# A change to a kernel

A Trainium2 kernel in raw Bass. Each change is traced through the code before it is run; then its result is given, and at the end why.

## The inputs

From the reference program:

~~~python
D_MODEL = 1024
BATCH = 1
SEQ = 1024
DEPTH = 2
N_A = max(1, DEPTH // 2)
N_B = DEPTH - N_A
D_CONV = D_MODEL
CONV_K = 3
N_HEADS = 16
HEAD_DIM = D_MODEL // N_HEADS
D_ATTN = N_HEADS * HEAD_DIM
Q_BLOCK = 128
EPS = 1e-6
DEPTH_2 = 1
CHUNK = 64
POOL_WINDOWS = (2, 4, 8, 16)
N_POOL_GROUPS = len(POOL_WINDOWS)
POOL_GROUP_DIM = D_MODEL // 8
POOL_DIM = N_POOL_GROUPS * POOL_GROUP_DIM
N_HEADS_2 = 8
HEAD_DIM_2 = D_MODEL // 16
V_HEAD_DIM = 2 * HEAD_DIM_2
QK_DIM = N_HEADS_2 * 2 * HEAD_DIM_2
V_DIM = N_HEADS_2 * V_HEAD_DIM
IN_DIM = POOL_DIM + 2 * QK_DIM + V_DIM
D_FF = 4 * D_MODEL
N_BRANCHES = 2
_drawn_inputs = setup_inputs
def setup_inputs(seed=0):
    out = dict(first_inputs(seed))
    for name, value in second_inputs(seed + 1).items():
        if name != "x":
            out[name + "_2"] = value
    return out
def setup_inputs(seed=0):
    import zlib
    import numpy as np
    out = dict(_drawn_inputs(seed))
    spreads = {}
    factors = {'a_mod_b': 3.24,
     'a_norm_g': 3.092,
     'kv_mod_b': 8.0,
     'kv_norm_g': 8.0,
     'b_mod_b': 7.354,
     'b_norm_g': 8.0,
     'g_k_2': 3.519,
     'g_sub_2': 2.973,
     'b_gate_2': 8.0,
     'pool_scale_2': 3.918}
    for name, (base, spread) in spreads.items():
        noise = np.random.default_rng([zlib.crc32(name.encode()), seed]).standard_normal(out[name].shape)
        drawn = base * np.exp(spread * noise) if base else spread * noise
        out[name] = __import__('jax').numpy.asarray(drawn.astype(out[name].dtype))
    for name, factor in factors.items():
        out[name] = (out[name] * factor).astype(out[name].dtype)
    return out
~~~

## The kernel

This version passes the check below. Parts that the changes do not touch are left out, as marked.

~~~python
from contextlib import ExitStack
import numpy as np
import concourse.bass as bass
from concourse import mybir
F32 = mybir.dt.float32
F32R = mybir.dt.float32r
ALU = mybir.AluOpType
ACT = mybir.ActivationFunctionType
AX_X = mybir.AxisListType.X
ds = bass.ds
P = 128
D = 1024
S = 1024
KT = D // P
ST = S // P
HALF = 512
DFF = 4 * D
FFQ = DFF // D
# ... lines 19 to 25 left out
C_BOUT = C_QZ + 2 * KT
C_POOL = C_BOUT + KT
# ... lines 28 to 36 left out
C_WO = C_AB + KT
C_FF = C_WO + KT
N_CHUNKS = C_FF + FFQ * 2 * KT
DOWN = FFQ * KT
UPS = DFF // (2 * P)
# ... lines 42 to 55 left out
PADW = 16
# ... lines 57 to 60 left out
USED = {}
_at = (1, 1, 1)
for _name, *_k in _USES:
    USED[_name] = _at
# ... lines 65 to 74 left out
class Links:
    def __init__(self, eng, sem):
        self.eng, self.sem, self.n = eng, sem, 0
# ... lines 78 to 80 left out
    def end(self, rounds):
# ... lines 82 to 102 left out
B_FIRST = ((0, 0, 0, 0, 0), (0, 4, 2, 0, 0), (0, 4, 2, 0, 0), (0, 4, 2, 0, 0),
           (0, 4, 2, 0, 0), (0, 9, 3, 0, 0), (0, 10, 2, 0, 4), (0, 18, 2, 0, 0))
B_FIRST_HALF = {4: 1, 6: 2, 7: 3}
# ... lines 106 to 111 stand in the diff
          (0, 6, 2, 0, 0), (0, 6, 2, 0, 0), (0, 6, 2, 0, 0), (0, 0, 0, 0, 0))
B_LAST_HALF = {3: 0, 6: 1}
NB = 2 * NG
# ... lines 115 to 124 left out
def block_kernel(nc, xt, cb, vecs, consts, mods, wst, out):
    with ExitStack() as ctx:
        def sem(name):
            return ctx.enter_context(nc.semaphore(name))
        at = [nc.sbuf_base]
        def place(name, cols, dt=F32, where=at):
# ... lines 131 to 135 left out
        X_AT = at[0]
        X = place("X", KT * S)
        at[0] = (at[0] + 127) // 128 * 128
        HH = place("HH", KT * S, F32R)
        HL_AT = at[0]
        HL = place("HL", KT * S, F32R)
        WR0 = place("WR0", D)
        WR0_AT = at[0] - 4 * D
        WH = [place(f"WH{i}", D, F32R) for i in range(2)]
        WH_AT = [at[0] - 8 * D, at[0] - 4 * D]
        WL = [place(f"WL{i}", D, F32R) for i in range(2)]
        WL_AT = [at[0] - 8 * D, at[0] - 4 * D]
        VEC = place("VEC", NV)
        at[0] = (at[0] + 127) // 128 * 128
        MOD_AT = at[0]
        MOD = place("MOD", N_MODS)
        COEF = place("COEF", 4 * KT + 32)
# ... lines 153 to 159 left out
        SM = place("SM", 16)
# ... lines 161 to 167 left out
        TMP, TMP_AT = [], []
# ... lines 169 to 178 left out
        XSQ = nc.alloc_sbuf_tensor_at("XSQ", [P, KT * S], F32, offset=HL_AT)
# ... lines 180 to 182 left out
        GH = place("GH", KT * S, F32R)
        GL = place("GL", KT * S, F32R)
# ... lines 185 to 204 left out
        XAT = (X_AT + 127) // 128 * 128
        def kt_at(base, k):
            return base + 4 * S * k
# ... lines 208 to 212 left out
        STG = {name: [nc.alloc_sbuf_tensor_at(f"STG{name}{i}", [P, S], F32, offset=at + 4 * S * n)
# ... lines 214 to 227 left out
        def at_bytes(name, offset, cols, dt=F32):
            return nc.alloc_sbuf_tensor_at(name, [P, cols], dt, offset=offset)
        U_RAW = [[kt_at(XAT, 4 * i + m) for m in range(2)] for i in range(2)]
        U_RAW = [[at_bytes(f"uRAW{i}{m}", a, D) for m, a in enumerate(pair)] for i, pair in enumerate(U_RAW)]
# ... lines 232 to 238 stand in the diff
        UC = [at_bytes(f"uC{i}", kt_at(XAT, 6 + i), S) for i in range(2)]
        UQ = [at_bytes(f"uQ{i}", TMP_AT[1 + 2 * i], S) for i in range(2)]
        r = [MOD_AT]
        dBD = place("dBD", P, F32, r)
        PS = ctx.enter_context(nc.psum_tensor("PS", [P, 8 * HALF], F32))
        PAIR = [PS[:, p * S:(p + 1) * S] for p in range(4)]
        OSUM = (S + HALF, 2 * S + HALF)
        OSUM_LAST = (2 * S, 2 * S + HALF)
        TB = 3 * S
        OB = 3 * S + HALF
        def scratch(name):
# ... lines 250 to 256 stand in the diff
        def turned_blocks(n, base=TB):
            return PS[:, base:base + n * P].rearrange("p (k q) -> p k q", q=P)
        def turn_bank(t, h, g):
# ... lines 260 to 267 left out
        def kt(t, i):
            return t[:, i * S:(i + 1) * S] if isinstance(i, int) else t[:, ds(i * S, S)]
# ... lines 270 to 273 left out
        def up_bank(i):
            return PS[:, U_BANK[i] * HALF:(U_BANK[i] + 1) * HALF]
        def right(i, kp, low=False, plain=False):
            t = (HLF, GLF)[kp // 2] if plain else ((HH, GH), (HL, GL))[low][kp // 2]
            return t[:, i * S + kp % 2 * HALF:i * S + (kp % 2 + 1) * HALF]
        def scaled_x(c):
            return kt(((HHF, HLF), (GHF, GLF))[c >= 6][c % 2], KT - 1)
        def scaled_half(kp, i, j):
            return scaled_x(2 * kp + i)[:, j * HALF:(j + 1) * HALF]
        P1C, U2 = (kt(GHF, KT - 1)[:, j * HALF:(j + 1) * HALF] for j in range(2))
# ... lines 284 to 297 stand in the diff
        ld_k = [sem(f"ld_k{i}") for i in range(KT)]
        ld_mod = [sem(f"ld_mod{i}") for i in range(2)]
        mod_done = sem("mod_done")
        ld_w1 = sem("ld_w1")
        sq_pair = sem("sq_pair")
        ld_w = sem("ld_w")
        w_hi = sem("w_hi")
        w_lo = sem("w_lo")
        chunk_done = sem("chunk_done")
        free = [sem(f"free{p}") for p in range(3)]
# ... lines 308 to 388 left out
        d_st = sem("d_st")
        ab_ld = [sem(f"ab_ld{i}") for i in range(2)]
        ab_m = sem("ab_m")
# ... lines 392 to 399 stand in the diff
        r_lo = sem("r_lo")
        wo_read = sem("wo_read")
        ss_half = sem("ss_half")
        ld_up = [sem(f"ld_up{i}") for i in range(2)]
        up_s = sem("up_s")
        up_hi = sem("up_hi")
        up_lo = sem("up_lo")
        up_p = sem("up_p")
        up_c = sem("up_c")
# ... lines 409 to 418 stand in the diff
        x_new = sem("x_new")
        block = ctx.enter_context(nc.Block())
        @block.sync
        def _(sp):
            def load_w(c, at=None):
                sp.wait_ge(w_lo, c)
                sp.dma_start(WR0[:, :], row(wst, c if at is None else at)).then_inc(ld_w, 16)
            def load_moved(c):
                if isinstance(c, int) and C_GA2 <= c < C_AB:
# ... lines 428 to 583 left out
            for n in range(KT):
# ... lines 585 to 587 left out
                if n < KT - 1:
                    load_w(C_AB + 3 + n)
                sp.dma_start(kt(X, n), x_d[n]).then_inc(ld_xr, 16)
            def load_up(n):
                for m in range(2):
# ... lines 593 to 677 stand in the diff
                for l, rr, a, z in ((lh, RH, start, False), (lh, RL, False, False), (ll, RH, False, stop)):
                    for q in (0, HALF):
                        last = pe.matmul(PS[:, dst0 + q:dst0 + q + HALF], l, rr[:, k * S + q:k * S + q + HALF],
                                         start=a, stop=z)
                return last
            def step(c, slot, pair, RH, RL, k, nk=KT, read=None):
                if k == 0:
                    pe.wait_ge(w_hi, c + 1)
                    pe.wait_ge(w_lo, c + 1)
# ... lines 687 to 1103 left out
            def up_pair(n):
                for i in range(7):
                    pe.wait_ge(up_hi, 7 * n + (i + 1))
                    pe.wait_ge(up_lo, 7 * n + (i + 1))
                    if i:
                        pe.wait_ge(up_e, 9 * (n - 1) + U_FREE[i])
                    else:
                        pe.wait_ge(up_c, n)
                    product(i, range(4)).then_inc(up_p, 1)
# ... lines 1113 to 1127 left out
            pe.wait_ge(r_lo, 21)
            for i in range(7):
                product(i, (2,))
                pe.wait_ge(r_lo, 21 + i + 1)
                product(i, (3,)).then_inc(up_p, 1)
                if i == 2:
                    pe.wait_ge(ss_half, 1)
                    half_squares(1)
            with pe.Fori(0, (UPS - 2) // 2) as i:
# ... lines 1137 to 1187 stand in the diff
            def split_w(c, slot):
                if isinstance(c, int) and c == 0:
                    act.wait_ge(ld_w, 16)
                else:
                    act.wait_ge(ld_w, 16 * c)
                    act.wait_ge(chunk_done, c)
                act.activation(WH[slot][:, :], WR0[:, :], ACT.Identity).then_inc(w_hi, 1)
# ... lines 1195 to 1206 left out
            def operand_hi(name, k, own):
# ... lines 1208 to 1210 left out
                src = STG[name][k % 4] if k < KT - 2 else own[k % 2]
# ... lines 1212 to 1217 left out
            for k in range(KT):
                act.wait_ge(ld_x[k // 2], 16)
                ins = act.activation(kt(XSQ, k), kt(X, k), ACT.Square)
# ... lines 1221 to 1232 left out
            def first_input(k):
# ... lines 1234 to 1237 left out
                if k == 3:
# ... lines 1239 to 1241 left out
                    for m in range(2):
                        ins = act.activation(SM[:, 12 + m:13 + m], PS[:, 3 * S + m * HALF:3 * S + m * HALF + 1], ACT.Identity)
# ... lines 1244 to 1610 left out
            def right_hi(kp, i):
                if i in R_TURN:
                    act.wait_ge(r_t, 4 * kp + R_TURN[i])
                    src = right(i, kp, plain=True)
                else:
                    act.wait_ge(r_g, 2 * kp + 1 + (i > 0))
                    src = scaled_half(kp, *((0, 0), (1, 0), None, None, (1, 1))[i])
                if kp == 2:
                    act.wait_ge(wo_read, i + 1)
                act.activation(right(i, kp), src, ACT.Identity).then_inc(r_hi, 1)
            def up_weights_hi(n, par, half, i, first=False):
                if i in U_SUM:
                    act.wait_ge(up_s, 4 * n + U_SUM[i])
                    act.activation(UH[i][:, :], ULF[i][:, :], ACT.Identity).then_inc(up_hi, 1)
                    return
                act.wait_ge(ld_up[par], 32 * half + 32)
# ... lines 1627 to 1633 stand in the diff
                act.activation(by_blocks(UH[i]), src, ACT.Identity).then_inc(up_hi, 1)
            for c in range(KT - 2):
                wait_new(c)
                if c in (2, 4):
                    act.wait_ge(r_lo, 7 * (c // 2))
# ... lines 1639 to 1662 left out
            def first_copy(n, first=False):
                act.wait_ge(up_p, 7 * n + 1)
                if first:
                    act.wait_ge(r_lo, 28)
                else:
                    act.wait_ge(up_e, 9 * (n - 1) + 2)
                act.activation(P1C, up_bank(0), ACT.Identity).then_inc(up_c, 1)
            def hidden(n, m, first=False):
# ... lines 1671 to 1681 stand in the diff
                for i in range(2 if first else 0, 5):
                    up_weights_hi(n + 1, par, half, i)
                hidden(n, 0, first)
                for i in range(5, 7):
                    up_weights_hi(n + 1, par, half, i)
                hidden(n, 1, first)
            act.wait_ge(ss, 5)
            act.activation(TP[:, 0:HALF], PS[:, 7 * HALF:8 * HALF], ACT.Ln, bias=EPSC[:, 0:1], scale=1.0 / D).then_inc(ss_half, 1)
# ... lines 1690 to 1693 left out
            act.activation(TP[:, HALF:S], PS[:, 7 * HALF:8 * HALF], ACT.Ln, bias=EPSC[:, 0:1], scale=1.0 / D).then_inc(ss_half, 1)
            act.wait_ge(ss_half, 2)
            act.activation(TP, TP, ACT.Exp, scale=-0.5).then_inc(rs, 1)
            up_pair(0, 1, 0, first=True)
            with act.Fori(0, (UPS - 2) // 2) as i:
# ... lines 1699 to 1722 stand in the diff
            def mul_mul(dst, src, scalar, other):
                return dve.scalar_tensor_tensor(out=dst, in0=src, scalar=scalar, in1=other, op0=ALU.mult, op1=ALU.mult)
            def mul_add(dst, src, scalar, other):
                return dve.scalar_tensor_tensor(out=dst, in0=src, scalar=scalar, in1=other, op0=ALU.mult, op1=ALU.add)
            def low(dst, value, high):
                return dve.tensor_tensor(dst, value, high.bitcast(F32), ALU.subtract)
            def add_square(n, acc, src):
# ... lines 1730 to 1733 left out
            def fill_lo(name, n_rs, scale, shift=None, before=None):
                for k in range(KT + 1):
# ... lines 1736 to 1743 left out
                    if k:
# ... lines 1745 to 1747 left out
                        if shift is None:
                            lo = dve.tensor_tensor(kt(HL, k - 1), tmp, hi, ALU.subtract)
                        else:
                            lo = dve.scalar_tensor_tensor(out=kt(HL, k - 1), in0=tmp, scalar=col(MOD, shift + k - 1),
                                                          in1=hi, op0=ALU.add, op1=ALU.subtract)
                        lo.then_inc(f_lo, 1)
            def operand_lo(name, k, own):
                dve.wait_ge(f_hi, FILL[name] + k + 1)
                src = STG[name][k % 4] if k < KT - 2 else own[k % 2]
                low(kt(HL, k), src[:, :], kt(HH, k)).then_inc(f_lo, 1)
            def coefficients(a, g, c, done=False):
                ins = dve.scalar_tensor_tensor(out=COEF[:, c:c + KT], in0=MOD[:, a:a + KT], scalar=1.0,
# ... lines 1760 to 2125 left out
            def add_new(c):
                at, _ = out_pair("wo", C_WO, c)
                dve.wait_ge(chunk_done, C_WO + c + 2)
                dve.tensor_tensor(kt(X, c), PAIR[at], kt(X, c), ALU.add).then_inc(free[at], 1)
            def turn_right(kp, i):
                if kp == 2:
                    dve.wait_ge(wo_read, i + 1)
                dst = right(i, kp, plain=True)
                if i == 2:
                    dve.wait_ge(r_g, 2 * kp + 1)
                    ins = dve.tensor_tensor(dst, scaled_half(kp, 0, 1), scaled_half(kp, 0, 0), ALU.subtract)
                elif i == 3:
                    dve.wait_ge(r_g, 2 * kp + 2)
                    dve.wait_ge(r_t, 4 * kp + 1)
                    ins = dve.tensor_tensor(dst, scaled_half(kp, 1, 1), right(2, kp, plain=True), ALU.subtract)
                elif i == 5:
                    ins = dve.tensor_tensor(dst, scaled_half(kp, 1, 1), scaled_half(kp, 0, 1), ALU.subtract)
                else:
                    dve.wait_ge(r_t, 4 * kp + 2)
                    ins = dve.tensor_tensor(dst, scaled_half(kp, 1, 0), right(3, kp, plain=True), ALU.subtract)
                ins.then_inc(r_t, 1)
            def right_lo(kp, i):
                dve.wait_ge(r_hi, 7 * kp + i + 1)
                dst = right(i, kp, True)
                src = right(i, kp, plain=True) if i in R_TURN else scaled_half(kp, *((0, 0), (1, 0), None, None, (1, 1))[i])
# ... lines 2151 to 2171 left out
                right_lo(2, i)
            for i in R_TURN:
                turn_right(3, i)
# ... lines 2175 to 2197 stand in the diff
                fill(0)
                dve.wait_ge(up_p, 7 * n + 4)
                dve.tensor_tensor(U2, up_bank(3), P1C, ALU.add).then_inc(up_e, 1)
                dve.wait_ge(up_e, e + 2)
                dve.tensor_tensor(UC[0][:, upper], up_bank(2), U2, ALU.add).then_inc(up_e, 1)
                fill(1)
                dve.wait_ge(up_p, 7 * n + 5)
                dve.wait_ge(up_e, e + 3)
                dve.tensor_tensor(UC[0][:, upper], up_bank(4), UC[0][:, upper], ALU.add).then_inc(up_e, 1)
                if first:
                    dve.wait_ge(rs, 4)
                dve.wait_ge(up_e, e + 4)
                relu_scaled(n, 0)
                fill(2)
                dve.wait_ge(up_p, 7 * n + 6)
                dve.tensor_tensor(U3, up_bank(5), U2, ALU.add).then_inc(up_e, 1)
                if not first:
                    dve.wait_ge(up_q, 2 * n)
                dve.wait_ge(up_e, e + 6)
                dve.tensor_tensor(UC[1][:, upper], up_bank(2), U3, ALU.add).then_inc(up_e, 1)
                fill(3)
                dve.wait_ge(up_p, 7 * n + 7)
                dve.tensor_tensor(UC[1][:, lower], up_bank(6), U3, ALU.add).then_inc(up_e, 1)
                dve.wait_ge(up_e, e + 8)
# ... lines 2222 to 2248 stand in the diff
                pool.wait_ge(w_hi, c + 1)
                pool.tensor_tensor(WL[slot][:, :], WR0[:, :], WH[slot][:, :].bitcast(F32), ALU.subtract).then_inc(w_lo, 1)
            split_w(0, 0)
            pool.wait_ge(w_hi, 2)
            pool.tensor_tensor(WL[1][:, :], WR1[:, :], WH[1][:, :].bitcast(F32), ALU.subtract).then_inc(w_lo, 1)
            last = C_QZ + 2
            split_w(2, 0)
            pool.wait_ge(w_hi, 4)
            pool.tensor_tensor(WL[1][:, :], WR3[:, :], WH[1][:, :].bitcast(F32), ALU.subtract).then_inc(w_lo, 1)
# ... lines 2258 to 2305 left out
            def up_weights(n, par, first=False):
                (a11, a12), (a21, a22) = [[alternate(raw, j) for j in range(2)] for raw in U_RAW[par]]
                def lo(i, src=None):
                    pool.wait_ge(up_hi, 7 * n + (i + 1))
                    pool.tensor_tensor(by_blocks(UL[i]), by_blocks(ULF[i]) if src is None else src,
                                       by_blocks(UH[i]).bitcast(F32), ALU.subtract).then_inc(up_lo, 1)
                def combine(i, one, two, op, back=None):
                    if not first:
                        pool.wait_ge(up_p, 7 * (n - 1) + (i + 1))
                    if back:
                        pool.wait_ge(up_s, 4 * n + back)
                    pool.tensor_tensor(by_blocks(ULF[i]), one, two, op).then_inc(up_s, 1)
# ... lines 2318 to 2326 left out
                if first:
                    pool.wait_ge(chunk_done, C_FF)
                combine(4, a12, s2, ALU.subtract, back=2)
                lo(3)
                combine(5, a11, a21, ALU.subtract)
                lo(4)
                lo(5)
                lo(6, a22)
            up_weights(0, 0, first=True)
            up_weights(1, 1)
# ... lines 2337 to 2350 stand in the diff
    a[:, :, :k // P] = w.reshape(k // P, P, n // P, P).transpose(2, 1, 0, 3)
    return a.reshape(n // P, P, D)
def _columns(v):
    return np.asarray(v).reshape(-1, P).T
def kernel(**inputs):
# ... lines 2356 to 2383 left out
    wst = np.stack(parts)
# ... lines 2385 to 2389 left out
    two = lambda v: np.concatenate([v, v])
    cols = {
# ... lines 2392 to 2420 left out
~~~

## The check

Each version is built for the chip and then run in the instruction-level simulator with its race detector on. The run must end, and the outputs must be finite and agree with the reference within bounds. A version can fail by a data race, a semaphore race, a deadlock, NaN or inf, wrong values, a read of memory that it has not written, or a refusal by the build. The simulator fills memory that was never written with NaN and refuses most reads of bytes that still belong to an earlier tile. The race detector takes semaphore waits and drains, with what follows from them, as order. Queue order serves between TensorE's matmuls and transposes, except in the row-tile case below; on another engine it does not order a compute instruction's write after an earlier compute instruction's read, whatever the distance. It also counts as data races, when nothing orders them, two engines on one PSUM bank and 32-partition quadrant, reads included; two matmuls from different row tiles of one tiling mode into one bank and quadrant; and two Pool instructions in which different Q7 cores both read or both write the same 16 partitions, the cores being counted from each operand's start partition. A wait on an engine's compute instruction covers its earlier compute instructions. Most reads of SBUF or PSUM bytes last written under another tensor's name are refused, padding included.

## Change 1, to the kernel above

~~~diff
--- before.py
+++ after.py
@@ -106,6 +106,9 @@
 U_BANK = (2, 3, 4, 5, 6, 0, 1)
 U_FREE = (0, 1, 7, 2, 4, 6, 8)
 U_SUM = {2: 1, 3: 2, 4: 3, 5: 4}
+R_STORED = (0, 1, 3, 4, 2, 5, 6)
+DOWNS = 2 * FFQ * KT // 2
+PASS = KT // 2
 R_TURN = {2: 1, 3: 2, 5: 3, 6: 4}
 B_HALF = {2: 0, 4: 1, 6: 2, 7: 3}
 B_LAST = ((0, 4, 2, 0, 0), (0, 4, 2, 0, 0), (0, 4, 2, 0, 0), (0, 4, 2, 0, 0),
@@ -232,7 +235,19 @@
         u_slots = (TMP_AT[0], kt_at(XAT, 2), kt_at(XAT, 3), WR0_AT, WH_AT[1], WL_AT[1], TMP_AT[2])
         UH = [at_bytes(f"uH{i}", a, HALF, F32R) for i, a in enumerate(u_slots)]
         UL = [at_bytes(f"uL{i}", a + 4 * HALF, HALF, F32R) for i, a in enumerate(u_slots)]
-        WL0F = at_bytes("WL0F", WL_AT[0], D)
+        UT = [at_bytes(f"uT{i}", a, S) for i, a in enumerate((WH_AT[0], WL_AT[0]))]
+        ext = [HL_AT - 4 * S, HL_AT + 4 * S * (KT - 1)]
+        D_RAW = [at_bytes(f"dRAW{i}", kt_at(XAT, i), S) for i in range(2)]
+        d_slots = [a + 4 * HALF * i for a in (*ext, kt_at(XAT, 4), kt_at(XAT, 5)) for i in range(2) if (a, i) != (ext[1], 1)]
+        DH = [at_bytes(f"dH{i}", a, HALF // 2, F32R) for i, a in enumerate(d_slots)]
+        DL = [at_bytes(f"dL{i}", a + 2 * HALF, HALF // 2, F32R) for i, a in enumerate(d_slots)]
+        DLF = [at_bytes(f"dLF{i}", a + 2 * HALF, HALF // 2) for i, a in enumerate(d_slots)]
+        d_sums = [a + 4 * HALF * i
+                  for a in (kt_at(XAT, 2), kt_at(XAT, 3), TMP_AT[0], WR0_AT, WH_AT[1], WL_AT[1], TMP_AT[2],
+                            kt_at(XAT, 6), kt_at(XAT, 7), TMP_AT[4] + 4 * PADW, TMP_AT[1], TMP_AT[3], WH_AT[0], WL_AT[0])
+                  for i in range(2)]
+        DM = [[at_bytes(f"dM{m}{i}", d_sums[7 * m + (i + 6) % 7 if m == 2 else 7 * m + i], HALF) for i in range(7)]
+              for m in range(PASS)]
         ULF = [at_bytes(f"uLF{i}", a + 4 * HALF, HALF) for i, a in enumerate(u_slots)]
         HHF, HLF, GHF, GLF = (at_bytes(n, a, KT * S) for n, a in
                               (("HHF", HL_AT - 4 * KT * S), ("HLF", HL_AT), ("GHF", GL_AT - 4 * KT * S), ("GLF", GL_AT)))
@@ -250,7 +265,7 @@
             return nc.dram_tensor(name, [KT, P, S], F32, kind="Internal").ap()
         k_hi, k_lo = (scratch(n) for n in ("k_hi", "k_lo"))
         x_f = scratch("x_f")
-        hid = nc.dram_tensor("hid", [DOWN, P, S], F32, kind="Internal").ap()
+        hid = nc.dram_tensor("hid", [UPS, 7, P, HALF], F32, kind="Internal").ap()
         v_t, y_b, m_p, g_a, y_d, x_b, x_d = (scratch(n) for n in ("v_t", "y_b", "m_p", "g_a", "y_d", "x_b", "x_d"))
         def at_blocks(t, r, lo, hi):
             return t[:, :].rearrange("p (k r q) -> p k r q", r=2, q=P)[:, lo:hi, r, :]
@@ -284,14 +299,13 @@
         U3 = kt(GLF, KT - 1)[:, 0:HALF]
         def alternate(t, j):
             return t[:, :].rearrange("p (k two q) -> p k two q", two=2, q=P)[:, :, j, :]
+        def down_block(par, n, j):
+            return D_RAW[par][:, n * HALF:(n + 1) * HALF].rearrange("p (k two q) -> p k two q", two=2, q=P)[:, :, j, :]
         def by_blocks(t):
             return t[:, :].rearrange("p (k q) -> p k q", q=P)
-        def A_TILE(at):
-            return HH, HL, HLF, at
-        def G_TILE(at):
-            return GH, GL, GLF, at
-        D_TILES = ((A_TILE(7), A_TILE(0), G_TILE(0), A_TILE(1), G_TILE(1), A_TILE(2), G_TILE(2), G_TILE(7)),
-                   tuple(tile(3 + n) for n in range(4) for tile in (A_TILE, G_TILE)))
+        def unit(e, i, plain=False, low=False):
+            t = (HLF, GLF)[e] if plain else ((HH, GH), (HL, GL))[low][e]
+            return kt(t, i)
         ld_c = sem("ld_c")
         ld_cb = sem("ld_cb")
         ld_x = [sem(f"ld_x{i}") for i in range(4)]
@@ -392,8 +406,11 @@
         ab_sg = sem("ab_sg")
         ga_late = [sem(f"ga_late{i}") for i in range(2)]
         gfe = sem("gfe")
-        st_xf = [sem(f"st_xf{i}") for i in range(4)]
-        ld_xf = sem("ld_xf")
+        xf_move = [sem(f"xf_move{i}") for i in range(4)]
+        up_t = sem("up_t")
+        st_t = sem("st_t")
+        dn_s = sem("dn_s")
+        dn_e = sem("dn_e")
         r_g = sem("r_g")
         r_t = sem("r_t")
         r_hi = sem("r_hi")
@@ -409,10 +426,7 @@
         up_e = sem("up_e")
         up_q = sem("up_q")
         st_h = [sem(f"st_h{i}") for i in range(2)]
-        dn_hi = sem("dn_hi")
-        dn_lo = sem("dn_lo")
-        end_half = sem("end_half")
-        end_res = sem("end_res")
+        dn_o = sem("dn_o")
         st_out = sem("st_out")
         st_x = sem("st_x")
         ld_xr = sem("ld_xr")
@@ -593,85 +607,82 @@
                     c = 2 * n + m
                     at = C_FF + c // KT * 2 * KT + c % KT
                     sp.dma_start(U_RAW[n % 2][m][:, :], wst[at]).then_inc(ld_up[n % 2], 16)
-            def load_down(n):
-                load_w(C_FF + n, C_FF + n // KT * 2 * KT + KT + n % KT)
-            def load_hidden(q, k):
-                _, _, raw, at = D_TILES[q % 2][k]
-                sp.dma_start(kt(raw, at), hid[KT * q + k]).then_inc(ld_k[k], 16)
+            def load_down(t):
+                e, m = t // PASS, t % PASS
+                for n in range(2):
+                    at = C_FF + e // 2 * 2 * KT + KT + 2 * m + n
+                    cols = slice(e % 2 * HALF, (e % 2 + 1) * HALF)
+                    sp.dma_start(D_RAW[t % 2][:, n * HALF:(n + 1) * HALF], wst[at][:, cols]).then_inc(ld_up[t % 2], 16)
+            def load_right(e, i):
+                sp.dma_start(unit(e % 2, i, plain=True).rearrange("p (k c) -> p k c", c=HALF),
+                             hid[2 * e:2 * e + 2, R_STORED[i]].rearrange("k p c -> p k c")).then_inc(ld_k[i], 16)
+            def load_sums(m):
+                for i, c, h in ((1, 2 * m, 0), (4, 2 * m, 1), (6, 2 * m + 1, 0), (5, 2 * m + 1, 1)):
+                    sp.dma_start(DM[m][i][:, :], x_f[c][:, h * HALF:(h + 1) * HALF]).then_inc(xf_move[m], 16)
+            def store_halves(n):
+                sp.wait_ge(up_q, 2 * n + 1)
+                sp.dma_start(hid[n, 0], UQ[0][:, 0:HALF]).then_inc(st_h[0], 16)
+                sp.wait_ge(up_q, 2 * n + 2)
+                sp.dma_start(hid[n, 1:3].rearrange("j p c -> p j c"),
+                             UQ[1][:, :].rearrange("p (j c) -> p j c", c=HALF)).then_inc(st_h[1], 16)
+            def store_turned(n):
+                for i in range(2):
+                    sp.wait_ge(up_t, 4 * n + 2 * i + 2)
+                    sp.dma_start(hid[n, 3 + 2 * i:5 + 2 * i].rearrange("j p c -> p j c"),
+                                 UT[i][:, :].rearrange("p (j c) -> p j c", c=HALF)).then_inc(st_t, 16)
             for c in range(KT):
                 if c < KT - 2:
                     load_w(C_WO + 2 + c)
                 at, n = out_pair("wo", C_WO, c)
                 sp.wait_ge(free[at], USED["wo"][at] + n + 1)
-                sp.dma_start(x_f[c], kt(X, c)).then_inc(st_xf[c // 2], 16)
+                sp.dma_start(x_f[c], kt(X, c)).then_inc(xf_move[c // 2], 16)
                 if c in (2, 6):
-                    sp.wait_ge(st_xf[c // 2 - 1], 32)
+                    sp.wait_ge(xf_move[c // 2 - 1], 32)
                     sp.wait_ge(sq, SQ["wo"] + c)
                     load_up(c // 4)
             for n in range(UPS - 1):
                 if n < UPS - 2:
                     sp.wait_ge(up_lo, 7 * (n + 1))
                     load_up(n + 2)
-                for m in range(2):
-                    sp.wait_ge(up_q, 2 * n + m + 1)
-                    sp.dma_start(hid[2 * n + m], UQ[m][:, :]).then_inc(st_h[m], 16)
-            for m in range(2):
-                sp.wait_ge(st_h[m], 16 * (UPS - 1))
-            sp.wait_ge(w_lo, C_FF)
-            sp.wait_ge(chunk_done, C_FF + 1)
-            sp.dma_start(WL0F[:, :], wst[C_FF + KT]).then_inc(ld_w, 16)
+                if n:
+                    store_turned(n - 1)
+                store_halves(n)
             sp.wait_ge(up_lo, 7 * (UPS - 1))
-            sp.wait_ge(ld_w, 16 * C_FF)
-            sp.dma_start(U_RAW[0][0][:, :], wst[C_FF + KT + 1]).then_inc(ld_w, 16)
-            load_hidden(0, 0)
+            load_down(0)
+            load_down(1)
             end = 7 * (UPS - 1)
             sp.wait_ge(up_p, end + 1)
-            load_hidden(0, 1)
-            load_hidden(0, 2)
-            sp.wait_ge(up_p, end + 2)
-            load_hidden(0, 3)
-            load_hidden(0, 4)
-            sp.wait_ge(up_p, end + 3)
-            load_hidden(0, 5)
-            load_hidden(0, 6)
-            sp.wait_ge(up_p, end + 4)
-            sp.wait_ge(ld_w, 16 * (C_FF + 1))
-            sp.dma_start(WR0[:, :], wst[C_FF + KT + 2]).then_inc(ld_w, 16)
-            sp.wait_ge(st_xf[3], 32)
-            sp.wait_ge(up_lo, 7 * UPS)
-            sp.wait_ge(up_q, 2 * UPS - 1)
-            sp.dma_start(hid[2 * UPS - 2], UQ[0][:, :]).then_inc(st_h[0], 16)
-            sp.wait_ge(up_e, 9 * UPS - 1)
-            load_hidden(0, 7)
-            sp.wait_ge(up_q, 2 * UPS)
-            sp.dma_start(hid[2 * UPS - 1], UQ[1][:, :]).then_inc(st_h[1], 16)
-            sp.wait_ge(up_p, 7 * UPS)
-            sp.wait_ge(w_lo, C_FF + 2)
-            for k in range(KT):
-                sp.dma_start(kt(X, k), x_f[k]).then_inc(ld_xf, 16)
+            load_right(0, 0)
+            store_turned(UPS - 2)
+            for i in range(1, 4):
+                sp.wait_ge(up_p, end + i + 1)
+                load_right(0, i)
+            load_sums(0)
+            for i in range(4, 7):
+                sp.wait_ge(up_p, end + i + 1)
+                load_right(0, i)
+            store_halves(UPS - 1)
+            load_sums(1)
             for m in range(2):
                 sp.wait_ge(st_h[m], 16 * UPS)
-            for n in range(DOWN - KT):
-                q = n // KT
-                if n:
-                    load_down(n + 2)
-                if n % KT == 0 and q:
-                    sp.wait_ge(chunk_done, C_FF + KT * q + 1)
-                load_hidden(q + 1, n % KT)
-            def wait_residual(k):
-                n = DOWN - KT + k
-                s = (C_FF + n) % 2
-                sp.wait_ge(free[s], n // 2 + (USED["ff"][s] + 1))
-            for n in range(DOWN - KT, DOWN - 2):
-                load_down(n + 2)
-            for k in range(KT - 1):
-                wait_residual(k)
-                sp.dma_start(out[k], kt(X, k)).then_inc(st_out, 16)
-            sp.wait_ge(end_res, 1)
-            sp.dma_start(out[KT - 1][:, 0:HALF], kt(X, KT - 1)[:, 0:HALF]).then_inc(st_out, 16)
-            wait_residual(KT - 1)
-            sp.dma_start(out[KT - 1][:, HALF:S], kt(X, KT - 1)[:, HALF:S]).then_inc(st_out, 16)
-            sp.wait_ge(st_out, 16 * KT + 16)
+            store_turned(UPS - 1)
+            load_sums(2)
+            sp.wait_ge(st_t, 32 * UPS)
+            load_sums(3)
+            for t in range(DOWNS):
+                e, m = t // PASS, t % PASS
+                if t < DOWNS - 2:
+                    sp.wait_ge(up_lo, 7 * (UPS + t + 1))
+                    load_down(t + 2)
+                if m == 0 and e < DOWNS // PASS - 1:
+                    sp.wait_ge(up_p, 7 * (UPS + t))
+                    for i in range(7):
+                        load_right(e + 1, i)
+                if e == DOWNS // PASS - 1:
+                    for n, (i, c, h) in enumerate(((1, 0, 0), (4, 0, 1), (5, 1, 1), (6, 1, 0))):
+                        sp.wait_ge(dn_o, 4 * m + n + 1)
+                        sp.dma_start(out[2 * m + c][:, h * HALF:(h + 1) * HALF], DM[m][i][:, :]).then_inc(st_out, 16)
+            sp.wait_ge(st_out, 16 * 2 * KT)
         @block.tensor
         def _(pe):
             def mm3(dst0, lh, ll, RH, RL, k, start, stop):
@@ -1137,51 +1148,33 @@
                 for m in range(2):
                     up_pair(2 * i + (1 + m))
             up_pair(UPS - 1)
-            u = USED["ff"]
-            def down_step(c, slot, pair, q, k):
-                high, low, _, at = D_TILES[q % 2][k]
-                if k == 0:
-                    pe.wait_ge(w_hi, c + 1)
-                    pe.wait_ge(w_lo, c + 1)
-                b = slice(k * P, (k + 1) * P)
-                last = mm3(pair * S, WH[slot][:, b], WL[slot][:, b], high, low, at, k == 0, k == KT - 1)
-                if k == KT - 1:
-                    last.then_inc(chunk_done, 1)
-            def half_step(slot, pair, q, h, k):
-                high, low, _, at = D_TILES[q % 2][k]
-                b, c0 = slice(k * P, (k + 1) * P), h * HALF
-                for n, (l, rr) in enumerate(((WH, high), (WH, low), (WL, high))):
-                    last = pe.matmul(PS[:, pair * S + c0:pair * S + c0 + HALF], l[slot][:, b],
-                                     rr[:, at * S + c0:at * S + c0 + HALF], start=k == 0 and n == 0, stop=k == KT - 1 and n == 2)
+            def down_product(i, e):
+                for kp in range(2):
+                    w = slice(kp * P, (kp + 1) * P)
+                    for n, (l, low) in enumerate(((DH, False), (DH, True), (DL, False))):
+                        last = pe.matmul(up_bank(i), l[i][:, w], right(i, kp + 2 * e, low),
+                                         start=kp == 0 and n == 0, stop=kp == 1 and n == 2)
                 return last
-            def down_pair(q, i, ms=(0, 1), first=False):
-                for m in ms:
-                    s = (C_FF + m) % 2
-                    slot = m
-                    c = 2 * i + (C_FF + KT * q + m)
-                    if first and q == 0:
-                        pe.wait_ge(up_e, 9 * (UPS - 1) + (8 if m else 1))
+            def down_pass(first_t, units, e, first=False):
+                for m in range(PASS):
+                    t = first_t + m
+                    for i in range(7):
+                        pe.wait_ge(up_hi, 7 * t + (7 * UPS + i + 1))
+                        pe.wait_ge(up_lo, 7 * t + (7 * UPS + i + 1))
                         if m == 0:
+                            pe.wait_ge(r_lo, units + (i + 1))
+                        if not (first and m == 0):
+                            pe.wait_ge(dn_e, 7 * t + (i - 6))
+                        elif i:
+                            pe.wait_ge(up_e, 9 * (UPS - 1) + U_FREE[i])
+                        else:
                             pe.wait_ge(up_c, UPS)
-                    pe.wait_ge(free[s], i + (KT // 2 * q + u[s]))
-                    for k in range(KT):
-                        if first and m == 0:
-                            pe.wait_ge(dn_lo, KT * q + k + 1)
-                        down_step(c, slot, s, q, k)
-            for q in range(FFQ):
-                down_pair(q, 0, first=True)
-                with pe.Fori(1, KT // 2 - (q == FFQ - 1)) as i:
-                    down_pair(q, i)
-            q = FFQ - 1
-            down_pair(q, KT // 2 - 1, (0,))
-            c, s = C_FF + DOWN - 1, (C_FF + 1) % 2
-            pe.wait_ge(free[s], u[s] + DOWN // 2 - 1)
-            pe.wait_ge(w_hi, c + 1)
-            pe.wait_ge(w_lo, c + 1)
-            for h in range(2):
-                for k in range(KT):
-                    last = half_step(1, s, q, h, k)
-                last.then_inc(chunk_done if h else end_half, 1)
+                        down_product(i, e).then_inc(up_p, 1)
+            down_pass(0, 28, 0, first=True)
+            with pe.Fori(0, DOWNS // PASS // 2 - 1) as i:
+                down_pass(2 * PASS * i + PASS, 14 * i + 35, 1)
+                down_pass(2 * PASS * i + 2 * PASS, 14 * i + 42, 0)
+            down_pass(DOWNS - PASS, 28 + 7 * (DOWNS // PASS - 1), 1)
         @block.scalar
         def _(act):
             links = Links(act, act_link)
@@ -1627,7 +1620,7 @@
                 if not first:
                     act.wait_ge(up_p, 7 * (n - 1) + (i + 1))
                 elif i == 1:
-                    act.wait_ge(st_xf[1], 32)
+                    act.wait_ge(xf_move[1], 32)
                 elif i == 6:
                     act.wait_ge(sq_added, SQ["wo"] + KT - 1)
                 src = alternate(U_RAW[par][1 if i == 6 else 0], 1 if i else 0)
@@ -1671,11 +1664,25 @@
                 act.wait_ge(up_e, 9 * n + (5 + 4 * m))
                 if not first:
                     act.wait_ge(st_h[m], 16 * n)
+                    act.wait_ge(up_t, 4 * n)
                 act.activation(UQ[m][:, :], UC[m][:, :], ACT.Square).then_inc(up_q, 1)
-            def hidden_hi(q, k):
-                high, _, raw, at = D_TILES[q % 2][k]
-                act.wait_ge(ld_k[k], 32 + 16 * (q + 1))
-                act.activation(kt(high, at), kt(raw, at), ACT.Identity).then_inc(dn_hi, 1)
+            def unit_hi(loads, e, i):
+                act.wait_ge(ld_k[i], loads)
+                act.activation(unit(e, i), unit(e, i, plain=True), ACT.Identity).then_inc(r_hi, 1)
+            def down_weights_hi(t, par, half, i):
+                if i in (2, 5):
+                    act.wait_ge(dn_s, 2 * t + (1 if i == 2 else 2))
+                elif i in (3, 4):
+                    act.wait_ge(up_s, 2 * t + (4 * UPS + i - 2))
+                else:
+                    act.wait_ge(ld_up[par], 32 * half + (16 * UPS + 32))
+                    if isinstance(t, int) and t == 0:
+                        act.wait_ge(up_lo, 7 * UPS)
+                    else:
+                        act.wait_ge(up_p, 7 * t + (7 * UPS + i - 6))
+                src = DLF[i][:, :] if i in U_SUM else down_block(par, 1 if i == 6 else 0, 1 if i else 0)
+                dst = DH[i][:, :] if i in U_SUM else by_blocks(DH[i])
+                act.activation(dst, src, ACT.Identity).then_inc(up_hi, 1)
             def up_pair(n, par, half, first=False):
                 if not first:
                     first_copy(n)
@@ -1699,24 +1706,35 @@
                 for m in range(2):
                     up_pair(2 * i + (1 + m), m, i + 1)
             first_copy(UPS - 1)
-            act.wait_ge(ld_w, 16 * C_FF)
-            act.activation(WH[0][:, :], WL0F[:, :], ACT.Identity).then_inc(w_hi, 1)
-            for k in range(5):
-                hidden_hi(0, k)
+            for i in range(3):
+                down_weights_hi(0, 0, 0, i)
+            unit_hi(48, 0, 0)
+            unit_hi(48, 0, 1)
+            for i in range(3, 5):
+                down_weights_hi(0, 0, 0, i)
             hidden(UPS - 1, 0)
-            hidden_hi(0, 5)
-            hidden_hi(0, 6)
-            act.wait_ge(ld_w, 16 * (C_FF + 1))
-            act.wait_ge(up_p, 7 * (UPS - 1) + 5)
-            act.activation(WH[1][:, :], U_RAW[0][0][:, :], ACT.Identity).then_inc(w_hi, 1)
+            unit_hi(48, 0, 2)
+            unit_hi(48, 0, 3)
+            for i in range(5, 7):
+                down_weights_hi(0, 0, 0, i)
+            unit_hi(48, 0, 4)
             hidden(UPS - 1, 1)
-            hidden_hi(0, 7)
-            for n in range(DOWN):
-                q = n // KT
-                if n < DOWN - 2:
-                    split_w(C_FF + n + 2, n % 2)
-                if q < FFQ - 1:
-                    hidden_hi(q + 1, n % KT)
+            unit_hi(48, 0, 5)
+            unit_hi(48, 0, 6)
+            def down_pass(t, half, loads, e, last=False):
+                for m in range(PASS):
+                    if not last:
+                        for i in ((0, 1), (2, 3), (4, 5), (6,))[m]:
+                            unit_hi(loads, 1 - e, i)
+                    if last and m == PASS - 1:
+                        return
+                    for i in range(7):
+                        down_weights_hi(t + (m + 1), (m + 1) % 2, half + (m + 1) // 2, i)
+            down_pass(0, 0, 64, 0)
+            with act.Fori(0, DOWNS // PASS // 2 - 1) as i:
+                down_pass(2 * PASS * i + PASS, 4 * i + 2, 32 * i + 80, 1)
+                down_pass(2 * PASS * i + 2 * PASS, 4 * i + 4, 32 * i + 96, 0)
+            down_pass(DOWNS - PASS, (DOWNS - PASS) // 2, 0, 1, last=True)
         @block.vector
         def _(dve):
             links = Links(dve, dve_link)
@@ -2175,23 +2193,52 @@
             square_added(KT - 1)
             for i in range(7):
                 right_lo(3, i)
-            def hidden_lo(q, k):
-                high, lo, raw, at = D_TILES[q % 2][k]
-                dve.wait_ge(dn_hi, KT * q + k + 1)
-                low(kt(lo, at), kt(raw, at), kt(high, at)).then_inc(dn_lo, 1)
+            def unit_lo(done, e, i):
+                dve.wait_ge(r_hi, done + (i + 1))
+                low(unit(e, i, low=True), unit(e, i, plain=True), unit(e, i)).then_inc(r_lo, 1)
+            def turn_hidden(n, first=False):
+                lower, upper = slice(0, HALF), slice(HALF, S)
+                dve.wait_ge(up_q, 2 * n + 2)
+                if not first:
+                    dve.wait_ge(st_t, 32 * n)
+                dve.tensor_tensor(UT[0][:, lower], UQ[0][:, upper], UQ[0][:, lower], ALU.subtract).then_inc(up_t, 1)
+                dve.wait_ge(up_t, 4 * n + 1)
+                dve.tensor_tensor(UT[0][:, upper], UQ[1][:, upper], UT[0][:, lower], ALU.subtract).then_inc(up_t, 1)
+                dve.tensor_tensor(UT[1][:, lower], UQ[1][:, upper], UQ[0][:, upper], ALU.subtract).then_inc(up_t, 1)
+                dve.wait_ge(up_t, 4 * n + 2)
+                dve.tensor_tensor(UT[1][:, upper], UQ[1][:, lower], UT[0][:, upper], ALU.subtract).then_inc(up_t, 1)
+            def down_sum(t, par, half, i, first=False):
+                if first:
+                    dve.wait_ge(up_lo, 7 * UPS)
+                else:
+                    dve.wait_ge(up_p, 7 * t + (7 * UPS + i - 6))
+                if i == 2:
+                    dve.wait_ge(ld_up[par], 32 * half + (16 * UPS + 32))
+                    one, two, op = down_block(par, 1, 0), down_block(par, 1, 1), ALU.add
+                else:
+                    one, two, op = down_block(par, 0, 0), down_block(par, 1, 0), ALU.subtract
+                dve.tensor_tensor(by_blocks(DLF[i]), one, two, op).then_inc(dn_s, 1)
             def relu_scaled(n, m):
                 dve.scalar_tensor_tensor(out=UC[m][:, :], in0=UC[m][:, :], scalar=0.0, in1=TP,
                                          op0=ALU.max, op1=ALU.mult).then_inc(up_e, 1)
-            def up_pair(n, first=False, between=()):
+            def up_pair(n, first=False, second=False, last=False):
                 def fill(at):
-                    for k in (between[at] if between else ()):
-                        hidden_lo(0, k)
+                    if at == 0 and not first:
+                        turn_hidden(n - 1, first=second)
+                    if not last:
+                        return
+                    if at == 0:
+                        down_sum(0, 0, 0, 2, first=True)
+                    if at == 1:
+                        down_sum(0, 0, 0, 5, first=True)
+                    for i in ((), (0, 1), (), (2, 3), (4, 5, 6))[at]:
+                        unit_lo(28, 0, i)
                 e = 9 * n
                 lower, upper = slice(0, HALF), slice(HALF, S)
                 dve.wait_ge(up_p, 7 * n + 2)
                 dve.wait_ge(up_c, n + 1)
                 if first:
-                    dve.wait_ge(st_xf[3], 32)
+                    dve.wait_ge(xf_move[3], 32)
                 else:
                     dve.wait_ge(up_q, 2 * n - 1)
                 dve.tensor_tensor(UC[0][:, lower], up_bank(1), P1C, ALU.add).then_inc(up_e, 1)
@@ -2222,27 +2269,72 @@
                 relu_scaled(n, 1)
                 fill(4)
             up_pair(0, first=True)
-            with dve.Fori(0, (UPS - 2) // 2) as i:
+            up_pair(1, second=True)
+            with dve.Fori(1, (UPS - 2) // 2) as i:
                 for m in range(2):
-                    up_pair(2 * i + (1 + m))
-            up_pair(UPS - 1, between=((0,), (1, 2), (3, 4), (5,), (6, 7)))
-            dve.wait_ge(ld_xf, 16 * KT)
-            for n in range(DOWN - 1):
-                s = (C_FF + n) % 2
-                dve.wait_ge(chunk_done, C_FF + n + 2)
-                x = kt(X, n % KT)
-                dve.tensor_tensor(x, PAIR[s], x, ALU.add).then_inc(free[s], 1)
-                if n < DOWN - KT:
-                    hidden_lo(n // KT + 1, n % KT)
-            s = (C_FF + 1) % 2
-            for h in range(2):
-                b = slice(h * HALF, (h + 1) * HALF)
-                x = kt(X, KT - 1)[:, b]
-                if h == 0:
-                    dve.wait_ge(end_half, 1)
+                    up_pair(2 * i + m)
+            up_pair(UPS - 2)
+            up_pair(UPS - 1, last=True)
+            def down_add(t, m, i, first=False):
+                dve.wait_ge(up_p, 7 * t + (7 * UPS + i + 1))
+                if first and i in (0, 2, 3):
+                    ins = dve.tensor_copy(DM[m][i][:, :], up_bank(i))
                 else:
-                    dve.wait_ge(chunk_done, C_FF + DOWN + 1)
-                dve.tensor_tensor(x, PAIR[s][:, b], x, ALU.add).then_inc(free[s] if h else end_res, 1)
+                    ins = dve.tensor_tensor(DM[m][i][:, :], up_bank(i), DM[m][i][:, :], ALU.add)
+                ins.then_inc(dn_e, 1)
+            def down_pass(t, half, done, e, first=False):
+                for m in range(PASS):
+                    if first:
+                        dve.wait_ge(xf_move[m], 96)
+                        if m > 1:
+                            dve.wait_ge(up_t, 4 * UPS)
+                        if m == 3:
+                            dve.wait_ge(st_t, 32 * UPS)
+                        links(dve.tensor_tensor(DM[m][6][:, :], DM[m][6][:, :], DM[m][5][:, :], ALU.subtract))
+                    else:
+                        dve.wait_ge(dn_e, 7 * (t + m) - 21)
+                    for i in range(3):
+                        down_add(t + m, m, i, first)
+                    down_sum(t + (m + 1), (m + 1) % 2, half + (m + 1) // 2, 2)
+                    for i in range(3, 6):
+                        down_add(t + m, m, i, first)
+                    down_sum(t + (m + 1), (m + 1) % 2, half + (m + 1) // 2, 5)
+                    for i in ((0, 1), (2, 3), (4, 5), (6,))[m]:
+                        unit_lo(done, 1 - e, i)
+                    down_add(t + m, m, 6, first)
+                    if first and m == 0:
+                        turn_hidden(UPS - 1)
+            down_pass(0, 0, 35, 0, first=True)
+            with dve.Fori(0, DOWNS // PASS // 2 - 1) as i:
+                down_pass(2 * PASS * i + PASS, 4 * i + 2, 14 * i + 42, 1)
+                down_pass(2 * PASS * i + 2 * PASS, 4 * i + 4, 14 * i + 49, 0)
+            dve.wait_ge(dn_e, 7 * (DOWNS - PASS))
+            for m in range(PASS):
+                t = DOWNS - PASS + m
+                a = [x[:, :] for x in DM[m]]
+                def add(i):
+                    down_add(t, m, i)
+                    dve.wait_ge(dn_e, 7 * t + i + 1)
+                def both(dst, one, two):
+                    return dve.tensor_tensor(dst, one, two, ALU.add)
+                add(0)
+                add(1)
+                both(a[1], a[0], a[1]).then_inc(dn_o, 1)
+                add(2)
+                if m < PASS - 1:
+                    down_sum(t + 1, (m + 1) % 2, (t + 1) // 2, 2)
+                add(3)
+                links(both(a[0], a[0], a[3]))
+                links(both(a[3], a[0], a[2]))
+                add(4)
+                both(a[4], a[4], a[3]).then_inc(dn_o, 1)
+                add(5)
+                links(both(a[0], a[0], a[5]))
+                if m < PASS - 1:
+                    down_sum(t + 1, (m + 1) % 2, (t + 1) // 2, 5)
+                both(a[5], a[0], a[2]).then_inc(dn_o, 1)
+                add(6)
+                both(a[6], a[6], a[0]).then_inc(dn_o, 1)
         @block.gpsimd
         def _(pool):
             def split_w(c, slot):
@@ -2337,14 +2429,36 @@
             with pool.Fori(0, (UPS - 2) // 2) as i:
                 for m in range(2):
                     up_weights(2 * i + (2 + m), m)
-            pool.wait_ge(w_hi, C_FF + 1)
-            pool.tensor_tensor(WL[0][:, :], WL0F[:, :], WH[0][:, :].bitcast(F32), ALU.subtract).then_inc(w_lo, 1)
-            pool.wait_ge(w_hi, C_FF + 2)
-            pool.wait_ge(up_p, 7 * (UPS - 1) + 6)
-            pool.tensor_tensor(WL[1][:, :], U_RAW[0][0][:, :], WH[1][:, :].bitcast(F32), ALU.subtract).then_inc(w_lo, 1)
-            with pool.Fori(1, DOWN // 2) as i:
+            def down_weights(t, par):
+                (a11, a12), (_, a22) = [[down_block(par, n, j) for j in range(2)] for n in range(2)]
+                def lo(i, src=None):
+                    pool.wait_ge(up_hi, 7 * t + (7 * UPS + i + 1))
+                    pool.tensor_tensor(by_blocks(DL[i]), by_blocks(DLF[i]) if src is None else src,
+                                       by_blocks(DH[i]).bitcast(F32), ALU.subtract).then_inc(up_lo, 1)
+                def combine(i, one, two):
+                    if isinstance(t, int) and t == 0:
+                        pool.wait_ge(up_lo, 7 * UPS)
+                    else:
+                        pool.wait_ge(up_p, 7 * t + (7 * UPS + i - 6))
+                    if i == 3:
+                        pool.wait_ge(dn_s, 2 * t + 1)
+                    else:
+                        pool.wait_ge(up_s, 2 * t + (4 * UPS + 1))
+                    pool.tensor_tensor(by_blocks(DLF[i]), one, two, ALU.subtract).then_inc(up_s, 1)
+                lo(0, a11)
+                lo(1, a12)
+                combine(3, by_blocks(DLF[2]), a11)
+                lo(2)
+                combine(4, a12, by_blocks(DLF[3]))
+                lo(3)
+                lo(4)
+                lo(5)
+                lo(6, a22)
+            down_weights(0, 0)
+            down_weights(1, 1)
+            with pool.Fori(1, DOWNS // 2) as i:
                 for m in range(2):
-                    split_w(2 * i + (C_FF + m), m)
+                    down_weights(2 * i + m, m)
 def _chunks(w):
     k, n = w.shape
     a = np.zeros((n // P, P, KT, P), w.dtype)
~~~

### Trace

1. Hunks in order, effects only.
   - Constants: `R_STORED`, `DOWNS` = 2·4·8//2 = 32, `PASS` = 4.
   - Buffers: `UT` over WH[0]/WL[0]; `D_RAW` over XAT tiles 0 and 1; `DH`/`DL`/`DLF` over HH tile 7, half of HL tile 7, and XAT 4 and 5; `DM[4][7]` over X, TMP and weight slots.
   - `hid` becomes [16, 7, P, HALF]; `down_block` and `unit` are new.
   - Semaphores `xf_move`, `up_t`, `st_t`, `dn_s`, `dn_e`, `dn_o` replace the old down-projection ones.
   - SP: new `load_down`, `load_right`, `load_sums`, `store_halves`, `store_turned` and a new tail.
   - PE: `down_product`/`down_pass` on `up_bank(i)`.
   - ACT: `unit_hi`, `down_weights_hi`, `down_pass`; `hidden` gains an `up_t` wait.
   - DVE: `turn_hidden`, `down_sum`, `unit_lo`, `down_add`, `down_pass`, final sums.
   - Pool: `down_weights`.

2. Algebra. Stored positions are b11, b21, b22, T1 = b12−b11, T2 = b22−T1, T3 = b22−b12, b21−T2. `R_STORED` gives right operands b11, b21, T1, T2, b22, T3, b21−T2. Left operands are a11, a12, a21+a22, S2 = S1−a11, a12−S2, a11−a21, a22. The last sums give c11 = P0+P1, U2 = P0+P3, c12 = U2+P2+P4, c22 = U2+P5+P2, c21 = U2+P5+P6. The residual for c21 is pre-reduced by that of c22 (`DM[m][6]` minus `DM[m][5]`) and `a[0]` returns it. The algebra agrees.

3. Slots. `d_slots` has seven entries of 2048 bytes: HH7 twice, HL7 once, XAT4 twice, XAT5 twice. DH is 1024 bytes and DL starts 1024 later, so they fit. `d_sums` has 28 halves. DM[0] covers XAT2, XAT3, TMP0 and half of WR0, which are up slots 1, 2, 0 and 3. `load_sums(0)` follows `up_p` ≥ 105+4, so products 0..3 have finished with them. The size of TMP[4] stands in left-out lines.

4. `ld_up` sharing: can `load_down(1)` help an older wait on `ld_up[1]`? Up loads bring each to 256. SP issues `load_down(1)` after `store_halves(14)` waits `up_q` ≥ 30. ACT's `hidden(14,1)` comes after all `up_weights_hi(15)`, whose wait is 32·7+32 = 256. The counts cannot mix.

5. UT and UQ in the up phase. `turn_hidden(n)` waits `st_t` ≥ 32n, and SP cannot issue the stores of n before it, so the count is exact. `hidden(n, m)` waits `up_t` ≥ 4n before rewriting UQ, which is after `turn_hidden(n-1)`. In `up_pair(n)`, `fill(0)` runs `turn_hidden(n - 1)`; at n = 15 that is `turn_hidden(14)`, so the DVE up phase ends with `up_t` = 60. Nothing in the up phase performs `turn_hidden(15)`.

6. Pool: `combine(3, by_blocks(DLF[2]), a11)` reads DLF[2], and `lo(2)` then writes the same bytes as DL[2] with only `up_hi` between, whose ACT instruction waits on `dn_s`. Does anything order write after read? The printed waits do not carry combine 3 into `lo(2)`. The printed up code shows `combine(4, a12, s2, ..., back=2)` followed by `lo(3)`, but the definition of `s2` is left out. This stays a possible race.

7. First unit. `ld_k[i]` stands at 32 before the down phase (the old code waited 32+16 for its first load), and `load_right(0, i)` brings it to 48. ACT's `unit_hi(48, 0, i)` for seven i brings `r_hi` from 28 to 35. DVE's fills bring `r_lo` to 35. SP's `load_right(0, 4..6)` come before `store_halves(15)`, and `hidden(15,1)` waits only `up_e` = 144, incremented before `fill(4)`. This part moves.

8. First down pass on DVE, m = 0, by hand.
   - `xf_move[0]` ≥ 96: `load_sums(0)` is issued; met.
   - `down_add(0, 0, 0..2)`: PE products 0..2 of t = 0; met, since `r_lo` reaches 35.
   - `down_sum(1, 1, 0, 2)`: needs `ld_up[1]` ≥ 288; `load_down(1)` is issued; met.
   - `down_add` 3..5 and `down_sum(1, 1, 0, 5)` are met.
   - `for i in ((0, 1), (2, 3), (4, 5), (6,))[m]: unit_lo(done, 1 - e, i)` with done = 35 and e = 0: `unit_lo(35, 1, 0)` waits `r_hi` ≥ 36.
   - Only afterwards come `down_add(..., 6, first)` and `if first and m == 0: turn_hidden(UPS - 1)`.

9. Who raises `r_hi` to 36? ACT's `down_pass(0, 0, 64, 0)` at m = 0 begins with `unit_hi(64, 1, 0)`: `act.wait_ge(ld_k[i], loads)` with loads 64. `ld_k[0]` is 48 after unit 0. The next 16 come from `load_right(1, 0)`.

10. When does SP issue `load_right(1, 0)`? Could it have been issued before? The calls ahead of the loop are all `load_right(0, ...)`. Unit 1 is loaded only in `for t in range(DOWNS)` at t = 0, `load_right(e + 1, i)`. Ahead of that loop SP runs `store_halves(UPS - 1)`, `load_sums(1)`, the two `st_h` waits, then `store_turned(UPS - 1)`. With n = 15 and i = 0 this waits `up_t` ≥ 4·15+2 = 62.

11. Who raises `up_t` from 60 to 62? `turn_hidden(15)` alone, which on DVE stands behind `unit_lo(35, 1, 0)`. The ring is: DVE waits `r_hi` 36 → ACT waits `ld_k[0]` 64 → SP waits `up_t` 62 → DVE. Each engine's stream is in order, and each wait precedes the work that would release the next.

12. Can another increment break the ring? `up_t` is incremented only in `turn_hidden`. In the printed down phase, `r_hi` is incremented only in `unit_hi`. The left-out lines cannot have raised `ld_k[0]` above 32 without moving the old 48 as well, and unit 0's wait of 48 uses that same base. The ring stands.

13. Remaining counts, briefly: unit 7 on PE waits `r_lo` 77+i+1, right for 28+7·7; `dn_o` order 1, 4, 5, 6 matches SP's list; 16 output DMAs give 256. None of this is reached.

14. Weighing: the stop at the first down pass is certain on every schedule, because the three in-order streams close a cycle. The Pool reuse of DLF[2] is only a possible race and matches a shape already present in the up code. The forecast is a deadlock among SP, ACT and DVE at `unit_lo(35, 1, 0)`, with `up_t` at 60 and `ld_k[0]` at 48.

Verdict before the run: it deadlocks (chance of passing: 3 in 100).

### Result

The version deadlocked.

~~~text
DeadlockException: Deadlock detected!
simulate(): machine quiescent with 12 timeline(s) still parked — deadlock:
  Core 0: ACT waits for SP, SP waits for DVE, DVE waits for ACT.
  The program has branches, so an instruction said to be still to come may never run.
  Core 0: ACT is stuck at I-11395 (Activation, kernel.py:1671): ld_k0 (Sem106) is 48 and must be >= 64. SP I-1148 (DMACopy, kernel.py:617) would add 16, but comes 12 instructions after I-1132, where SP is stuck; 6 more instructions would add to it.
  Core 0: SP is stuck at I-1132 (DMACopy, kernel.py:631): up_t (Sem224) is 60 and must be >= 62. DVE I-14495 (TensorTensor, kernel.py:2204) would add 1, but comes 4 instructions after I-14488, where DVE is stuck; 3 more instructions would add to it.
  Core 0: DVE is stuck at I-14488 (TensorTensor, kernel.py:1746): r_hi (Sem230) is 35 and must be >= 36. ACT I-11395 (Ac
~~~

## Trying a fix

Steps 8 to 11 found this ring: ACT holds `ld_k0` at 48 of 64, SP `up_t` at 60 of 62, DVE `r_hi` at 35 of 36. `turn_hidden(UPS - 1)` must precede `unit_lo`; moving it keeps the order before `load_sums(3)`, whose bytes `UT` uses.

~~~diff
--- before.py
+++ after.py
@@ -2300,9 +2300,9 @@
                         down_add(t + m, m, i, first)
                     down_sum(t + (m + 1), (m + 1) % 2, half + (m + 1) // 2, 5)
+                    if first and m == 0:
+                        turn_hidden(UPS - 1)
                     for i in ((0, 1), (2, 3), (4, 5), (6,))[m]:
                         unit_lo(done, 1 - e, i)
                     down_add(t + m, m, 6, first)
-                    if first and m == 0:
-                        turn_hidden(UPS - 1)
             down_pass(0, 0, 35, 0, first=True)
             with dve.Fori(0, DOWNS // PASS // 2 - 1) as i:
~~~

`turn_hidden(15)` needs only `up_q` 32 and `st_t` 480, both reachable before unit 1 is loaded. It lifts `up_t` to 64, so SP stores, fills the remaining sums and loads unit 1. DVE has by then waited for `r_hi` 35, so the `ld_k` counts stay apart. The main risk is a hidden fault: the Pool reuse of `DLF[2]` after `combine(3)`, or an overlap in left-out lines. The later counts agree, so a pass is expected. Chance of passing: 77 in 100.

The patched version passed the check.

The patched version passed, which confirms the cause; it was not run on a chip. The patch cures the fault. It gives up only doing `unit_lo` and `down_add` 6 of the first step ahead of the four subtractions. Loading unit 1 before SP's `store_turned(UPS - 1)` would also open the ring, but would need care with `ld_k`. The forecast's "needs only `up_q` 32 and `st_t` 480" omits the waits for `up_t` 61 and 62, which `turn_hidden(15)` meets itself.

## Why change 1 failed

The deciding rule is in the code: each stream meets its waits in order, so work queued behind a wait cannot help to release it. Before the change, `up_e` ≥ `9 * UPS - 1`, raised inside `up_pair`, was the last DVE count that SP awaited before loading the second unit. The unsatisfiable waits would hang a chip too: the Trainium skill's page "Debugging Trainium Hangs" lists an unsatisfiable set of semaphore waits as a cause.

The trace in hindsight. The trace's forecast was right, with the real cause; steps 8 to 11 decided it.

Step 6 is right that the printed waits do not carry combine 3 into `lo(2)`. ACT's `down_weights_hi` for i = 3 and 4 waits `up_s`, but i = 2 waits `dn_s`, so that route is missing. Yet `lo(2)` writes `DL[2]` after `combine(3, ...)` on the same Pool queue, with equal start partition and the same block shape. The check as described does not take that queue order as order between a read and a later write. Still, the patched version keeps these lines and passed, so the checker raised no race there. The doubt is settled for the check, not for the chip.

Step 7 is false in "waits only `up_e` = 144": `hidden(15, 1)` also waits `st_h[1]` ≥ 240 and `up_t` ≥ 60. Both are reached, so the step's conclusion holds.

Step 3 left the TMP[4] size to unprinted lines; step 12 leaned on left-out increments.

To carry over. When work is re-queued across engines, follow each wait to the instruction that satisfies it, and check that this instruction does not stand behind a wait that, directly or through other engines, only work queued after the first wait can release.
